# A change to a kernel

A Trainium2 kernel in Tile for eight cores. Each change is traced through the code before it is run; then its result is given, and at the end why.

## The inputs

From the reference program:

~~~python
D_MODEL = 1024
BATCH = 1
SEQ = 256
DEPTH = 1
DEC_BATCH = 1
DEC_SEQ = 1024
PAST_LEN = 128
GLA_HEADS = 4
GLA_DK = 64
GLA_DV = 128
GLA_QK_WIDTH = GLA_HEADS * GLA_DK
GLA_WIDTH = GLA_HEADS * GLA_DV
GLA_GATE_RANK = 16
GLA_GATE_TAU = 16.0
GLA_CHUNK = 64
RWKV_HEAD = 64
RWKV_WIDTH = D_MODEL - GLA_WIDTH
RWKV_HEADS = RWKV_WIDTH // RWKV_HEAD
RWKV_DECAY_RANK = 64
RWKV_AAA_RANK = 64
RWKV_GATE_RANK = 128
RWKV_GN_EPS = 64e-5
MIX_WIDTH = GLA_WIDTH + RWKV_WIDTH
GLA_SPLITS = (GLA_QK_WIDTH, GLA_QK_WIDTH, GLA_WIDTH, GLA_WIDTH, GLA_GATE_RANK, GLA_GATE_RANK)
RWKV_SPLITS = (RWKV_WIDTH, RWKV_WIDTH, RWKV_WIDTH, RWKV_DECAY_RANK, RWKV_DECAY_RANK, RWKV_AAA_RANK, RWKV_GATE_RANK)
GLA_COLS = sum(GLA_SPLITS)
RWKV_COLS = sum(RWKV_SPLITS)
IN_COLS = GLA_COLS + RWKV_COLS
D_FF = 2816
MEM_TOKENS = 256
MEM_HEADS = 4
MEM_HEAD_DIM = D_MODEL // MEM_HEADS
LN_EPS = 1e-5
DEEPNORM_ALPHA = (2.0 * DEPTH) ** 0.25
DEEPNORM_BETA = (8.0 * DEPTH) ** -0.25
~~~

The reference program's inputs, by name, type and shape, before any split over the cores:

~~~text
x_prompt: bfloat16 [1, 256, 1024]
x_sample: bfloat16 [1, 1024, 1024]
mem_prompt: bfloat16 [1, 256, 1024]
mem_sample: bfloat16 [1, 256, 1024]
ffn1_w_in: bfloat16 [1, 1024, 5632]
ffn1_w_out: bfloat16 [1, 2816, 1024]
ln_ffn1_g: bfloat16 [1, 1024]
ln_ffn1_b: bfloat16 [1, 1024]
mix_w_in: bfloat16 [1, 1024, 3424]
gla_gate_up_fwd: bfloat16 [1, 16, 256]
gla_gate_b_fwd: bfloat16 [1, 256]
gla_gate_up_bwd: bfloat16 [1, 16, 256]
gla_gate_b_bwd: bfloat16 [1, 256]
gla_norm_g: bfloat16 [1, 512]
rwkv_mu_prev: bfloat16 [1, 1856]
rwkv_mu_next: bfloat16 [1, 1856]
rwkv_w0_fwd: bfloat16 [1, 512]
rwkv_w_up_fwd: bfloat16 [1, 64, 512]
rwkv_w0_bwd: bfloat16 [1, 512]
rwkv_w_up_bwd: bfloat16 [1, 64, 512]
rwkv_a0: bfloat16 [1, 512]
rwkv_a_up: bfloat16 [1, 64, 512]
rwkv_g_up: bfloat16 [1, 128, 512]
rwkv_k_k: bfloat16 [1, 512]
rwkv_k_a: bfloat16 [1, 512]
rwkv_r_k: bfloat16 [1, 8, 64]
rwkv_lnx_g: bfloat16 [1, 512]
rwkv_lnx_b: bfloat16 [1, 512]
mix_w_out: bfloat16 [1, 1024, 1024]
ln_mix_g: bfloat16 [1, 1024]
ln_mix_b: bfloat16 [1, 1024]
mem_ln_g: bfloat16 [1, 1024]
mem_ln_b: bfloat16 [1, 1024]
ca_w_q: bfloat16 [1, 1024, 1024]
ca_w_kv: bfloat16 [1, 1024, 2048]
ca_w_o: bfloat16 [1, 1024, 1024]
ln_ca_g: bfloat16 [1, 1024]
ln_ca_b: bfloat16 [1, 1024]
ffn2_w_in: bfloat16 [1, 1024, 5632]
ffn2_w_out: bfloat16 [1, 2816, 1024]
ln_ffn2_g: bfloat16 [1, 1024]
ln_ffn2_b: bfloat16 [1, 1024]
~~~

## The kernel

This version passes the check below. Parts that the changes do not touch are left out, as marked.

~~~python
import math
import numpy as np
import ml_dtypes
from concourse import mybir
import concourse.bass as bass
from concourse.replica_groups import get_cc_xor_peer_info
ACT = mybir.ActivationFunctionType
ALU = mybir.AluOpType
BF = mybir.dt.bfloat16
F32 = mybir.dt.float32
HF = mybir.dt.float16
U16 = mybir.dt.uint16
P = 128
GROUPS = [list(range(8))]
ALPHA = 2.0 ** 0.25
NT = 164
NFF = 22
DECAY_SCALE = -math.exp(-0.5)
DUMP = None
def dump(name, ap):
    if DUMP is not None:
        DUMP(name, ap)
def input_shard_spec():
    return {}
def _consts():
    cols, parts, off = {}, [], 0
    def add(name, a):
        nonlocal off
        full = np.zeros((P, a.shape[1]), np.float32)
        full[: a.shape[0]] = a
        cols[name] = (off, a.shape[1])
        parts.append(full)
        off += a.shape[1]
    i = np.arange(P)
    r, c = i[:, None], i[None, :]
    add("ident", np.eye(P))
    add("ones1k", np.full((P, P), 1.0 / 1024))
    blk = (r // 64 == c // 64).astype(np.float32)
    add("blk64", blk)
# ... lines 40 to 46 left out
    strict = [(r < c).astype(np.float32), (r > c).astype(np.float32)]
    r3, c3 = np.arange(32)[:, None], np.arange(32)[None, :]
    incl3 = [(r3 <= c3) * 1.0, (r3 >= c3) * 1.0]
    strict3 = [(r3 < c3) * 1.0, (r3 > c3) * 1.0]
# ... lines 51 to 57 left out
    for l in range(7):
# ... lines 59 to 61 left out
        add(f"lv{l}_1", lo.T)
    return cols, np.concatenate(parts, 1).astype(ml_dtypes.bfloat16)
def kernel(tc, ins, outs):
    nc = tc.nc
    V, S, T, G = nc.vector, nc.scalar, nc.tensor, nc.gpsimd
    ccols, cdata = _consts()
    cdram = nc.inline_tensor(cdata, name="consts_tab")
    pm = np.ones((8, P, 2), np.float32)
    pm[0, :, 0] = 0
    pm[7, :, 1] = 0
    mdram = nc.inline_tensor(pm, name="edge_tab")
    pid = nc.sync.partition_id()
    pida = nc.scalar.partition_id()
    pidg = nc.gpsimd.partition_id()
    from contextlib import ExitStack
    es = ExitStack()
    with es:
        pool = es.enter_context(tc.sbuf_pool(name="main", bufs=1))
        wpool = es.enter_context(tc.sbuf_pool(name="wts", bufs=1))
        psp = es.enter_context(tc.psum_pool(name="ps", bufs=1))
        def ps(shape, dt=F32, tag="ps", bufs=8):
            return psp.tile(shape, dt, name="ps_" + tag, tag=tag, bufs=bufs)
        def sb(shape, dt, name, tag=None, bufs=1):
            return pool.tile(shape, dt, name=name, tag=tag or name, bufs=bufs)
        def wtile(shape, name):
            return wpool.tile(shape, BF, name=name, tag="w", bufs=5)
        def mm(out, lhsT, rhs, start=True, stop=True, **kw):
            T.matmul(out, lhsT, rhs, start=start, stop=stop, **kw)
        X, XP = ins["x_sample"][0], ins["x_prompt"][0]
        ct = sb([P, cdata.shape[1]], BF, "consts")
        nc.scalar.dma_start(out=ct[:, 0:P], in_=cdram[:, 0:P])
        xs = [sb([P, 1024], BF, f"xs{t}", tag=("sgS", "Tm")[t]) for t in range(2)]
        xp = [sb([36, 1024], BF, f"xp{t}", tag=("sgP", "TT")[t]) for t in range(2)]
        nc.sync.dma_start(out=xs[0][:], in_=X[bass.ds(pid * 128, 128), :])
        nc.sync.dma_start(out=xs[1][:], in_=X[bass.ds(((pid + 9 - 2 * (pid % 2)) % 8) * 128, 128), :])
        for t, (eng, q) in enumerate(((nc.scalar, pida), (nc.gpsimd, (pidg + 9 - 2 * (pidg % 2)) % 8))):
            eng.dma_start(out=xp[t][1:33, :], in_=XP[bass.ds(q * 32, 32), :])
            eng.dma_start(out=xp[t][0:1, :], in_=XP[bass.ds((q * 32 + 255) % 256, 1), :])
            eng.dma_start(out=xp[t][33:34, :], in_=XP[bass.ds((q * 32 + 32) % 256, 1), :])
            eng.dma_start(out=xp[t][34:35, :], in_=X[bass.ds((q * 128 + 1023) % 1024, 1), :])
            eng.dma_start(out=xp[t][35:36, :], in_=X[bass.ds((q * 128 + 128) % 1024, 1), :])
        nc.scalar.dma_start(out=ct[:, P:], in_=cdram[:, P:])
        def C(name):
            o, n = ccols[name]
            return ct[:, o : o + n]
        edge = sb([P, 2], F32, "edge")
        nc.scalar.dma_start(out=edge[:], in_=mdram[bass.ds(pida, 1), :, :].rearrange("o p c -> (o p) c"))
        def ffn_in_load(w, c):
            wt = wtile([P, 8, 2, 256], "win")
            for h in range(2):
                nc.sync.dma_start(
                    out=wt[:, :, h, :],
                    in_=w[:, h * 2816 + c * 256 : h * 2816 + (c + 1) * 256].rearrange("(k p) f -> p k f", p=P),
                )
            return wt
        ident = C("ident")
        identH = sb([P, P], HF, "identH")
        G.tensor_copy(identH[:], ident)
        va = sb([P, P], BF, "va")
        vb = sb([P, P], BF, "vb")
# ... lines 122 to 124 left out
        row = [0, 0]
        def vec(which, name, n=None):
            t = (va, vb)[which]
            ap = ins[name][tuple(slice(None) for _ in ins[name].shape)].flatten()
            n = n or ap.shape[0]
            k = n // P
            r0 = row[which]
            G.dma_start(out=t[r0 : r0 + k, :], in_=ap[0 : k * P].rearrange("(r c) -> r c", c=P))
            pcol[name] = (which, r0)
            row[which] += k
        for nme in ["ln_ffn1_g", "ln_ffn1_b", "mem_ln_g", "mem_ln_b", "ln_mix_g", "ln_mix_b", "ln_ca_g", "ln_ca_b",
                    "ln_ffn2_g", "ln_ffn2_b"]:
            vec(0, nme)
        for nme in ["rwkv_mu_prev", "rwkv_mu_next"]:
            ap = ins[nme][tuple(slice(None) for _ in ins[nme].shape)].flatten()
            r0 = row[1]
            G.dma_start(out=vb[r0 : r0 + 13, :], in_=ap[0:1664].rearrange("(r c) -> r c", c=P))
# ... lines 142 to 148 left out
        pvb = sb([P, P], F32, "pvb")
        def pv(name, k=0, n=1, rows=slice(0, P)):
            which, r0 = pcol[name]
            return (pva, pvb)[which][rows, r0 + k : r0 + k + n]
# ... lines 153 to 165 left out
        def ffn(w_in, w_out, xin, n, zout):
            hT = sb([P, NFF, NT], HF, "hT")
            for c in range(11):
                wt = ffn_in_load(w_in, c)
                pg = ps([P, 2, n])
                pu = ps([P, 2, n])
                for which, pp in ((0, pg), (1, pu)):
                    for j in range(2):
                        for k in range(8):
                            mm(pp[:, j, :], wt[:, k, which, j * P : (j + 1) * P], xin(k), k == 0, k == 7)
                sg = sb([P, 2, n], HF, "sg", bufs=2)
                S.activation(sg[:], pg[:], ACT.Silu)
                V.tensor_tensor(hT[:, 2 * c : 2 * c + 2, 0:n], sg[:], pu[:], ALU.mult)
            for c in range(4):
                po = ps([P, 2, n])
                wts = []
                for hh in range(2):
                    wt = wtile([P, 11, 256], "wout")
                    nc.sync.dma_start(out=wt[:], in_=w_out[hh * 1408 : hh * 1408 + 1408, c * 256 : c * 256 + 256].rearrange("(j p) f -> p j f", p=P))
                    wts.append(wt)
                for j2 in range(2):
                    for j in range(NFF):
                        mm(po[:, j2, :], wts[j // 11][:, j % 11, j2 * P : (j2 + 1) * P], hT[:, j, 0:n], j == 0, j == NFF - 1)
                if c == 0:
                    S.preload_act_table_set("natural_log_exp_and_others")
                zout(c, po)
        def layer_norm(z, n, g, b, out, eps):
            sq = sb([P, 8, NT], BF, "lnsq")
            for c in range(4):
                V.tensor_tensor(sq[:, 2 * c : 2 * c + 2, 0:n], z[:, 2 * c : 2 * c + 2, 0:n], z[:, 2 * c : 2 * c + 2, 0:n], ALU.mult)
            s1 = ps([P, n])
            s2 = ps([P, n])
            for k in range(8):
                mm(s1[:], C("ones1k"), z[:, k, 0:n], k == 0, k == 7)
            for k in range(8):
                mm(s2[:], C("ones1k"), sq[:, k, 0:n], k == 0, k == 7)
            mean = sb([P, NT], HF, "lnmean")
            msq = sb([P, NT], F32, "lnmsq")
            var = sb([P, NT], F32, "lnvar")
            rstd = sb([P, NT], HF, "lnrstd")
            V.tensor_copy(mean[:, 0:n], s1[:])
            S.activation(msq[:, 0:n], s1[:], ACT.Square)
            V.scalar_tensor_tensor(var[:, 0:n], s2[:], float(eps), msq[:, 0:n], ALU.add, ALU.subtract)
            V.tensor_scalar(var[:, 0:n], var[:, 0:n], float(eps), None, ALU.max)
            S.activation(var[:, 0:n], var[:, 0:n], ACT.Ln)
            S.activation(rstd[:, 0:n], var[:, 0:n], ACT.Exp, scale=-0.5)
            tt = sb([P, 8, NT], HF, "lnt", tag="lnsq")
            for c in range(4):
                sl = slice(2 * c, 2 * c + 2)
                V.tensor_tensor(tt[:, sl, 0:n], z[:, sl, 0:n], mean[:, 0:n].unsqueeze(1).broadcast_to([P, 2, n]), ALU.subtract)
                V.tensor_tensor(tt[:, sl, 0:n], tt[:, sl, 0:n], rstd[:, 0:n].unsqueeze(1).broadcast_to([P, 2, n]), ALU.mult)
                for k in range(2 * c, 2 * c + 2):
                    V.tensor_scalar(out(k), tt[:, k, 0:n], pv(g, k), pv(b, k), ALU.mult, ALU.add)
        mT = sb([P, 8, 512], HF, "mT", tag="sc")
        wkv = sb([P, 8, 256], BF, "wkv", tag="bkbd")
        kvmine = sb([P, 1024], HF, "kvmine", tag="Ps")
        memt = [sb([P, 1024], BF, f"memt{i}", tag=("Tm", "TT", "Xb", "Bt")[i]) for i in range(4)]
        def mem_load():
            for s4 in range(4):
                src = (ins["mem_prompt"], ins["mem_sample"])[s4 // 2][0]
                nc.sync.dma_start(out=memt[s4][:], in_=src[(s4 % 2) * P : (s4 % 2 + 1) * P, :])
            for hh in range(2):
                nc.sync.dma_start(
                    out=wkv[:, :, hh * P : (hh + 1) * P],
                    in_=ins["ca_w_kv"][0][:, bass.ds(hh * 1024 + pid * P, P)].rearrange("(k p) f -> p k f", p=P),
                )
        def params():
            for t, o in ((va, pva), (vb, pvb)):
                pt = ps([P, P], BF)
                T.transpose(pt[:], t[:], ident)
                V.tensor_copy(o[:], pt[:])
        mud = []
        def mu_diag():
            mp0, mn0 = pcol["rwkv_mu_prev"][1], pcol["rwkv_mu_next"][1]
            cmu = sb([P, 15], F32, "cmu")
            V.tensor_tensor(cmu[:], pvb[:, mp0 : mp0 + 15], pvb[:, mn0 : mn0 + 15], ALU.add)
            V.tensor_scalar(cmu[:], cmu[:], -1.0, 1.0, ALU.mult, ALU.add)
            for j, (t, o) in enumerate(((pvb, mp0), (cmu, 0), (pvb, mn0))):
                dg = sb([P, 15, P], HF, f"diag{j}", tag=("Xb", "WU", "Bt")[j])
                for i in range(15):
                    V.tensor_scalar(dg[:, i, :], identH[:], t[:, o + i : o + i + 1], None, ALU.mult)
                mud.append(dg)
        mag = sb([P, 4, 2], F32, "memag")
        def mem_stats(s4):
            st = sb([P, 2, 6], F32, "memst", bufs=2)
            for hh in range(2):
                V.bn_stats(st[:, hh, :], memt[s4][:, hh * 512 : (hh + 1) * 512])
            V.bn_aggr(mag[:, s4, :], st[:])
        def mem_rstd():
            V.tensor_scalar(mag[:, :, 1], mag[:, :, 1], 1e-5, None, ALU.add)
            S.activation(mag[:, :, 1], mag[:, :, 1], ACT.Ln)
            S.activation(mag[:, :, 1], mag[:, :, 1], ACT.Exp, scale=-0.5)
        def mem_trans(s4):
            mn = sb([P, 1024], HF, "memn", tag=("WU", "bk")[s4 % 2])
            V.tensor_scalar(mn[:], memt[s4][:], mag[:, s4, 0:1], mag[:, s4, 1:2], ALU.subtract, ALU.mult)
            pt = ps([P, 8, P], HF)
            for k in range(8):
                T.transpose(pt[:, k, :], mn[:, k * P : (k + 1) * P], identH[:])
            for k in range(8):
                V.tensor_scalar(mT[:, k, s4 * P : (s4 + 1) * P], pt[:, k, :], pv("mem_ln_g", k), pv("mem_ln_b", k), ALU.mult, ALU.add)
        def mem_kv():
            pk = ps([P, 512])
            for k in range(8):
                mm(pk[:], wkv[:, k, 0:P], mT[:, k, :], k == 0, k == 7)
            S.copy(kvmine[:, 0:512], pk[:])
            pk = ps([P, 4, P])
            for t4 in range(4):
                for k in range(8):
                    mm(pk[:, t4, :], mT[:, k, t4 * P : (t4 + 1) * P], wkv[:, k, P : 2 * P], k == 0, k == 7)
            S.copy(kvmine[:, 512:1024], pk[:].rearrange("p a b -> p (a b)"))
        par = pid % 2
        z1 = sb([P, 8, NT], HF, "z")
        zsend = sb([P, 8, NT], HF, "zsend", tag="bt")
        zrecv = sb([P, 8, NT], HF, "zrecv", tag="kt")
        hT1 = sb([P, 11, 2, NT], HF, "hT1", tag="hT")
        w_in, w_out = ins["ffn1_w_in"][0], ins["ffn1_w_out"][0]
        for c in range(6):
            nj = 2 if c < 5 else 1
            wt = wtile([P, 8, 2, 256], "win")
            for h in range(2):
                nc.sync.dma_start(
                    out=wt[:, :, h, 0 : nj * P],
                    in_=w_in[:, bass.ds(par * 1408 + (h * 2816 + c * 256), nj * P)].rearrange("(k p) f -> p k f", p=P),
                )
            if c == 2:
                mem_load()
            if c == 4:
                params()
            for j in range(nj):
                pg = ps([P, 2, NT])
                pu = ps([P, 2, NT])
                for which, pp in ((0, pg), (1, pu)):
                    for k in range(8):
                        mm(pp[:], wt[:, k, which, j * P : (j + 1) * P], xT[:, k, :, :], k == 0, k == 7)
                sg = sb([P, 2, NT], HF, "sg", bufs=2)
                S.activation(sg[:], pg[:], ACT.Silu)
                V.tensor_tensor(hT1[:, 2 * c + j, :, :], sg[:], pu[:], ALU.mult)
        S.preload_act_table_set("natural_log_exp_and_others")
        for s4 in range(4):
            mem_stats(s4)
        mem_rstd()
        for c in range(4):
            wt = wtile([P, 11, 256], "wout")
            nc.sync.dma_start(out=wt[:], in_=w_out[bass.ds(par * 1408, 1408), c * 256 : c * 256 + 256].rearrange("(j p) f -> p j f", p=P))
            for j2 in range(2):
                po = ps([P, 2, NT])
                for j in range(11):
                    mm(po[:], wt[:, j, j2 * P : (j2 + 1) * P], hT1[:, j, :, :], j == 0, j == 10)
                m = 2 * c + j2
                S.copy(zsend[:, m, :], po[:, 1, :])
                V.scalar_tensor_tensor(z1[:, m, :], po[:, 0, :], 0.5 / ALPHA, xT[:, m, 0, :], ALU.mult, ALU.add)
            if c:
                mem_trans(c - 1)
        with tc.collective(replica_groups=GROUPS, shared_outs=[zrecv[:]], sems=4, alternate_barrier_sems=True) as cc:
            for arm in tc.SwitchCoreId([mybir.EngineType.Pool], n=128):
                peer = get_cc_xor_peer_info(arm.logical, 1, node_id_4=arm.node_id_4)
                for c in range(4):
                    cs = slice(2 * c, 2 * c + 2)
                    cc.remote_dma(zrecv[:, cs, :], zsend[:, cs, :], remote_sem=cc.sems[c], pid=peer.peer_pid,
                                  routing_id=peer.peer_routing_id, dma_engine_mask=peer.peer_dma_mask)
            for c in range(4):
                cc.wait_inc(cc.sems[c], 16, acquire=[zrecv[:, 2 * c : 2 * c + 2, :]])
        mem_trans(3)
        mem_kv()
        for c in range(4):
            cs = slice(2 * c, 2 * c + 2)
            V.scalar_tensor_tensor(z1[:, cs, :], zrecv[:, cs, :], 0.5 / ALPHA, z1[:, cs, :], ALU.mult, ALU.add)
        x1T = sb([P, 8, NT], HF, "x1T")
        layer_norm(z1, NT, "ln_ffn1_g", "ln_ffn1_b", lambda k: x1T[:, k, :], 1e-5 / ALPHA ** 2)
        mu_diag()
        for col, e in ((0, 0), (130, 0), (129, 1), (163, 1)):
            V.tensor_scalar(x1T[:, :, col], x1T[:, :, col], edge[:, e : e + 1], None, ALU.mult)
        dump("x1T", x1T[:])
        def broadcast(dst, src, sems_name, **kw):
            with tc.collective(replica_groups=GROUPS, shared_outs=[dst], sems=1) as cc:
                (recv,) = cc.sems
                inc = cc.remote_dma_broadcast_einops(dst, src, remote_sem=recv, **kw)
                cc.wait_inc(recv, inc, acquire=[dst])
        mw = ins["mix_w_in"][0]
        def wload(src, c0, n):
            wt = wtile([P, 8, 512], "wmix")
            nc.sync.dma_start(out=wt[:, :, 0:n], in_=src[:, c0 : c0 + n].rearrange("(k p) f -> p k f", p=P))
            return wt
        wup = sb([P, 2, 512], BF, "wup")
        G.memset(wup[:], 0.0)
        G.dma_start(out=wup[0:64, 0, :], in_=ins["rwkv_w_up_fwd"][0])
        G.dma_start(out=wup[64:128, 1, :], in_=ins["rwkv_w_up_bwd"][0])
        w0 = sb([P, 2, 512], BF, "w0")
        G.memset(w0[:], 0.0)
        G.dma_start(out=w0[0:1, 0, :], in_=ins["rwkv_w0_fwd"][:, :])
        G.dma_start(out=w0[0:1, 1, :], in_=ins["rwkv_w0_bwd"][:, :])
        gup = sb([32, 2, 256], BF, "gup")
        G.memset(gup[:], 0.0)
        G.dma_start(out=gup[0:16, 0, :], in_=ins["gla_gate_up_fwd"][0])
        G.dma_start(out=gup[16:32, 1, :], in_=ins["gla_gate_up_bwd"][0])
        gb0 = sb([32, 2, 256], BF, "gb0")
        G.memset(gb0[:], 0.0)
        G.dma_start(out=gb0[0:1, 0, :], in_=ins["gla_gate_b_fwd"][:, :])
        G.dma_start(out=gb0[0:1, 1, :], in_=ins["gla_gate_b_bwd"][:, :])
        aup = sb([64, 512], BF, "aup")
        G.dma_start(out=aup[:], in_=ins["rwkv_a_up"][0])
        gateup = sb([P, 512], BF, "gateup")
        G.dma_start(out=gateup[:], in_=ins["rwkv_g_up"][0])
        def proj(pp, wt, c0, m):
            for k in range(8):
                mm(pp, wt[:, k, c0 : c0 + m], x1T[:, k, :], k == 0, k == 7)
        def shift(wt, c0, idx, m, n, out, out_p):
            pp = ps([m, n, NT])
            for j in range(n):
                proj(pp[:, j, :], wt, c0 + j * P, m)
            psb = sb([P, 2, NT], HF, "sh_p", bufs=3)
            S.copy(psb[0:m, 0:n, :], pp[:])
            pq = ps([m, n, 162])
            for j in range(n):
                for o in range(3):
                    mm(pq[:, j, :], mud[o][0:m, idx + j, 0:m], psb[0:m, j, o : o + 162], o == 0, o == 2)
            V.tensor_copy(out, pq[:, :, 0:128])
            V.tensor_copy(out_p, pq[:, :, 130:162])
        def shift1(wt, c0, idx, m, t):
            shift(wt, c0, idx, m, 1, t[:, 0:128].unsqueeze(1), t[:, 128:160].unsqueeze(1))
        S.preload_act_table_set("sigmoid_and_others")
        wt = wtile([P, 8, 512], "wmix")
        nc.sync.dma_start(out=wt[:, :, 0:32], in_=mw[:, 1536:1568].rearrange("(k p) f -> p k f", p=P))
        nc.sync.dma_start(out=wt[:, :, 32:352], in_=mw[:, 3104:3424].rearrange("(k p) f -> p k f", p=P))
        wdT = sb([P, 160], HF, "wdT")
        shift1(wt, 32, 12, P, wdT)
        adT = sb([64, 160], HF, "adT")
        shift1(wt, 160, 13, 64, adT)
        gdT = sb([P, 160], HF, "gdT")
        shift1(wt, 224, 14, P, gdT)
        ggT = sb([32, 160], HF, "ggT")
        pp = ps([32, NT])
        proj(pp[:], wt, 0, 32)
        S.copy(ggT[:, 0:128], pp[:, 1:129])
        S.copy(ggT[:, 128:160], pp[:, 131:163])
        S.activation(wdT[:], wdT[:], ACT.Tanh)
        S.activation(gdT[:], gdT[:], ACT.Sigmoid)
        sgS = sb([P, 2, 512], HF, "sgS")
        sgP = sb([P, 2, 512], HF, "sgP")
        G.memset(sgP[:], 0.0)
        for d in range(2):
            pp = ps([P, 512])
            mm(pp[:], wdT[:, 0:128], wup[:, d, :], True, False)
            mm(pp[:], C("row0"), w0[:, d, :], False, True)
            S.activation(sgS[:, d, :], pp[:], ACT.Sigmoid)
            pp = ps([32, 512])
            mm(pp[:], wdT[:, 128:160], wup[:, d, :], True, False)
            mm(pp[:], C("row0")[:, 0:32], w0[:, d, :], False, True)
            S.activation(sgP[0:32, d, :], pp[:], ACT.Sigmoid)
        aT = sb([P, 4, 160], HF, "aT")
        for i in range(4):
            pp = ps([P, 160])
            mm(pp[:], aup[:, i * P : (i + 1) * P], adT[:])
            S.activation(aT[:, i, :], pp[:], ACT.Sigmoid, bias=pv("rwkv_a0", i))
        gateT = sb([P, 4, 160], HF, "gateT")
        for i in range(4):
            pp = ps([P, 160])
            mm(pp[:], gateup[:, i * P : (i + 1) * P], gdT[:])
            V.tensor_copy(gateT[:, i, :], pp[:])
        def rw_block(c0, idx0, name):
            o = sb([P, 4, 160], HF, name)
            wt = wload(mw, 1568 + c0, 512)
            for i in (0, 2):
                shift(wt, i * P, idx0 + i, P, 2, o[:, i : i + 2, 0:128], o[:, i : i + 2, 128:160])
            return o
        ggn = sb([P, 4, 160], HF, "ggn")
        wt = wload(mw, 1024, 512)
        for i in range(4):
            pp = ps([P, NT])
            proj(pp[:], wt, i * P, P)
            sgm = sb([P, NT], HF, "sgm", bufs=2)
            S.activation(sgm[:], pp[:], ACT.Sigmoid)
            V.scalar_tensor_tensor(ggn[:, i, 0:128], pp[:, 1:129], pv("gla_norm_g", i), sgm[:, 1:129], ALU.mult, ALU.mult)
            V.scalar_tensor_tensor(ggn[:, i, 128:160], pp[:, 131:163], pv("gla_norm_g", i), sgm[:, 131:163], ALU.mult, ALU.mult)
        S.preload_act_table_set("natural_log_exp_and_others")
        laS = sb([P, 2, 256], HF, "laS")
        laP = sb([P, 2, 256], HF, "laP")
        G.memset(laP[:], 0.0)
        for src_, n, out_ in ((ggT[:, 0:128], 128, laS), (ggT[:, 128:160], 32, laP)):
            pp = ps([n, 2, 256])
            for d in range(2):
                mm(pp[:, d, :], src_, gup[:, d, :], True, False)
                mm(pp[:, d, :], C("row0")[0:32, 0:n], gb0[:, d, :], False, True)
            ab = sb([P, 2, 256], F32, "la_ab", bufs=2)
            S.activation(ab[0:n], pp[:], ACT.Abs)
            S.activation(ab[0:n], ab[0:n], ACT.Exp, scale=-1.0)
            S.activation(ab[0:n], ab[0:n], ACT.Ln, bias=1.0)
            V.scalar_tensor_tensor(out_[0:n], pp[:], 0.0, ab[0:n], ALU.min, ALU.subtract)
        krT = rw_block(512, 4, "krT")
        rT = rw_block(0, 0, "rT")
        kkT = sb([P, 4, 160], HF, "kkT")
        kq = sb([P, 4, 160], BF, "kq")
        for i in range(4):
            V.tensor_scalar(kkT[:, i, :], krT[:, i, :], pv("rwkv_k_k", i), None, ALU.mult)
        V.tensor_tensor(kq[:], kkT[:], kkT[:], ALU.mult)
        rn = sb([P, 4, 160], F32, "rn")
        for i in range(0, 4, 2):
            pp = ps([P, 2, 160])
            mm(pp[:], C("blk64"), kq[:, i : i + 2, :])
            V.tensor_scalar(rn[:, i : i + 2, :], pp[:], 1e-24, None, ALU.max)
        rnb = sb([P, 4, 160], F32, "rnb")
        S.activation(rn[:], rn[:], ACT.Ln, scale=2.0 ** 30)
        lnb = sb([P, 1], F32, "lnb")
        V.memset(lnb[:], 15.0 * math.log(2.0))
        S.activation(rnb[:], rn[:], ACT.Exp, scale=-0.5, bias=lnb[:])
        V.tensor_tensor(kkT[:], kkT[:], rnb[:], ALU.mult)
        k2T = sb([P, 4, 160], HF, "k2T")
        for i in range(4):
            ka1 = sb([P, 1], F32, "ka1", bufs=4)
            V.tensor_scalar(ka1[:], pv("rwkv_k_a", i), -1.0, 1.0, ALU.mult, ALU.add)
            V.tensor_scalar(k2T[:, i, :], aT[:, i, :], pv("rwkv_k_a", i), ka1[:], ALU.mult, ALU.add)
        V.tensor_tensor(k2T[:], k2T[:], krT[:], ALU.mult)
        nbT = sb([P, 4, 160], HF, "nbT")
        V.tensor_scalar(nbT[:], aT[:], -1.0, None, ALU.mult)
        V.tensor_tensor(nbT[:], nbT[:], kkT[:], ALU.mult)
        ar = sb([P, 2, 4, 2, 160], BF, "ar")
        bt = sb([P, 2, 4, 160], BF, "bt")
        kt = sb([P, 2, 4, 160], BF, "kt")
        rho = sb([P, 2, 4, 2], BF, "rho")
        for d in range(2):
            for i in range(4):
                pp = ps([P, 322])
                for which, (sg_, tri, o, n) in enumerate(((sgS, C(f"tri{d}"), 0, 128), (sgP, C(f"trip{d}"), 128, 32))):
                    l = sg_[:, d, i * P : (i + 1) * P]
                    mm(pp[:, o : o + n], l, tri[:, 0:n])
                    mm(pp[:, 160 + o : 160 + o + n], l, tri[:, n : 2 * n])
                    mm(pp[:, 320 + which : 321 + which], l, C("half")[:, 0:1])
                E = sb([P, 322], BF, "E", bufs=2)
                E2 = sb([P, 160], BF, "E2", bufs=2)
                S.activation(E[:], pp[:], ACT.Exp, scale=DECAY_SCALE)
                S.activation(E2[:], pp[:, 0:160], ACT.Exp, scale=-DECAY_SCALE)
                V.tensor_tensor(ar[:, d, i, 1, :], rT[:, i, :], E[:, 0:160], ALU.mult)
                V.tensor_tensor(ar[:, d, i, 0, :], kkT[:, i, :], E[:, 160:320], ALU.mult)
                V.tensor_tensor(bt[:, d, i, :], nbT[:, i, :], E2[:], ALU.mult)
                V.tensor_tensor(kt[:, d, i, :], k2T[:, i, :], E2[:], ALU.mult)
                V.tensor_copy(rho[:, d, i, :], E[:, 320:322])
        vT = rw_block(1024, 8, "vT")
        bon = sb([P, 4, 160], HF, "bon")
        V.tensor_tensor(kq[:], rT[:], k2T[:], ALU.mult)
        for i in range(4):
            V.tensor_scalar(bon[:, i, :], kq[:, i, :], pv("rwkv_r_k", i), None, ALU.mult)
        bonv = sb([P, 4, 160], HF, "bonv")
        for i in range(0, 4, 2):
            pp = ps([P, 2, 160])
            mm(pp[:], C("blk64"), bon[:, i : i + 2, :])
            V.tensor_tensor(bonv[:, i : i + 2, :], pp[:], vT[:, i : i + 2, :], ALU.mult)
        def plain_block(c0, name, scales):
            o = sb([P, 4, 160], HF, name)
            wt = wload(mw, c0, 512)
            for i in (0, 2):
                pp = ps([P, 2, NT])
                for j in range(2):
                    proj(pp[:, j, :], wt, (i + j) * P, P)
                S.mul(o[:, i : i + 2, 0:128], pp[:, :, 1:129], scales[i // 2])
                S.mul(o[:, i : i + 2, 128:160], pp[:, :, 131:163], scales[i // 2])
            return o
        qkT = plain_block(0, "qkT", (0.125, 1.0))
        vgT = plain_block(512, "vgT", (1.0, 1.0))
        sc = sb([P, 20, 4, P], HF, "sc")
        Tm = sb([P, 20, P], HF, "Tm")
        TT = sb([P, 20, P], HF, "TT")
        G.tensor_copy(Tm[:], ident.unsqueeze(1).broadcast_to([P, 20, P]))
        G.tensor_copy(TT[:], ident.unsqueeze(1).broadcast_to([P, 20, P]))
        def lvmask(l, d, n):
            return C(f"lv{l}_{d}").bitcast(U16).unsqueeze(1).broadcast_to([P, n, P])
        def half(ap, l, par):
            return ap.rearrange("p u (b q m) -> p u b q m", q=2, m=1 << l)[:, :, :, par, :]
        def lvh(l, d, par, n):
            v = C(f"lv{l}_{d}").bitcast(U16).rearrange("p (b q m) -> p b q m", q=2, m=1 << l)[:, :, par, :]
            return v.unsqueeze(1).broadcast_to([P, n, 64 >> l, 1 << l])
        def evac_scores(u, d, pp):
            dst = sc[:, u, :, :].rearrange("p a b -> p (a b)")
            V.copy_predicated(half(TT[:, u : u + 1, :], 0, 1 - d), lvh(0, 1 - d, 1 - d, 1), half(pp[:, 0:P].unsqueeze(1), 0, 1 - d))
            if u % 2 == 0:
                V.tensor_tensor(dst, pp[:], C(f"smask{d}"), ALU.mult)
            else:
                raw = sb([P, 512], F32, "scr", tag="la_ab", bufs=2)
                S.copy(raw[:], pp[:])
                G.tensor_tensor(dst, raw[:], C(f"smask{d}"), ALU.mult)
        for d in range(2):
            for h in range(8):
                i, hp = h // 2, h % 2
                hs = slice(hp * 64, hp * 64 + 64)
                pp = ps([P, 512])
                pv4 = pp[:].rearrange("p (x y c) -> p x y c", x=2, y=2)
# ... lines 551 to 553 left out
            for hp in range(2):
                hs = slice(hp * 64, hp * 64 + 64)
                pp = ps([P, 512])
                pv4 = pp[:].rearrange("p (x y c) -> p x y c", x=2, y=2)
                mm(pp[:], C("zeros")[hs, :], C("smask0")[hs, :], True, True)
                for i in range(4):
                    qs = slice(i * 32, i * 32 + 32)
                    mm(pv4[qs, :, 0, qs], bt[hs, d, i, 128:160], ar[hs, d, i, :, 128:160], False, True, skip_group_check=True, tile_position=(hp * 64, i * 32))
                    mm(pv4[qs, :, 1, qs], kt[hs, d, i, 128:160], ar[hs, d, i, :, 128:160], False, True, skip_group_check=True, tile_position=(hp * 64, i * 32))
                evac_scores(16 + d * 2 + hp, d, pp)
        Bt = sb([P, 20, P], BF, "Bt")
        bk = sb([P, 2, 16, 64], BF, "bk")
        vtok = sb([P, 8, 64], HF, "vtok")
        vpu = sb([P, 2, 64], HF, "vpu")
        bkbd = sb([P, 2, 4, 4, 64], BF, "bkbd")
# ... lines 569 to 579 left out
        pt = ps([P, 4, P], HF)
# ... lines 581 to 583 left out
        pt = ps([P, 6, P], BF)
# ... lines 585 to 598 left out
        def vunit(u):
            return vtok[:, u % 8, :] if u < 16 else vpu[:, u % 2, :]
# ... lines 601 to 611 left out
        for d in range(2):
            for i in range(2):
# ... lines 614 to 618 left out
                E = sb([P, 162], BF, "Eg", bufs=2)
# ... lines 620 to 647 left out
        pt = ps([P, 4, P], BF)
# ... lines 649 to 659 left out
        pt = ps([64, 2, P], BF)
# ... lines 661 to 671 left out
        Xb = sb([P, 20, P], HF, "Xb")
# ... lines 673 to 676 left out
            def tview(t):
                return t[:].rearrange("p u (b m) -> p u b m", m=1 << l)
# ... lines 679 to 710 left out
        WU = sb([P, 20, P], BF, "WU")
# ... lines 712 to 716 left out
        FS = 388
# ... lines 718 to 763 left out
        QT = sb([P, 8, 160], BF, "QT", tag="Bt")
# ... lines 765 to 774 left out
        pp = ps([P, 2, 4, 32])
# ... lines 776 to 823 left out
        py = ps([P, 4, P])
# ... lines 825 to 847 left out
        pop = ps([P, 4, 32])
# ... lines 849 to 898 left out
        def square_proj(w, src, evac):
            for c in range(2):
                wt = wload(w, c * 512, 512)
                for j2 in range(2):
                    pp = ps([P, 2, 160])
                    for j in range(2):
                        for k in range(8):
                            mm(pp[:, j, :], wt[:, k, (j2 * 2 + j) * P : (j2 * 2 + j + 1) * P], src[:, k, :], k == 0, k == 7)
                    evac(c * 4 + j2 * 2, pp)
        z2 = sb([P, 8, NT], HF, "z")
        def z_mix(k0, pp):
            V.scalar_tensor_tensor(z2[:, k0 : k0 + 2, 0:128], pp[:, :, 0:128], 1.0 / ALPHA, x1T[:, k0 : k0 + 2, 1:129], ALU.mult, ALU.add)
            V.scalar_tensor_tensor(z2[:, k0 : k0 + 2, 128:160], pp[:, :, 128:160], 1.0 / ALPHA, x1T[:, k0 : k0 + 2, 131:163], ALU.mult, ALU.add)
# ... lines 912 to 943 left out
        PT = sb([P, 4, 2, 160], HF, "PT", tag="ar")
# ... lines 945 to 949 left out
        pt = ps([P, 2, P], HF)
# ... lines 951 to 965 left out
        def z_ca(k0, pp):
            V.scalar_tensor_tensor(z3[:, k0 : k0 + 2, 0:160], pp[:], 1.0 / ALPHA, x2T[:, k0 : k0 + 2, :], ALU.mult, ALU.add)
# ... lines 968 to 972 left out
        def z_ffn2(c, po):
            V.scalar_tensor_tensor(z4[:, 2 * c : 2 * c + 2, 0:160], po[:], 0.5 / ALPHA, x3T[:, 2 * c : 2 * c + 2, :], ALU.mult, ALU.add)
# ... lines 975 to 979 left out
        pt = ps([P, 8, P], HF)
# ... lines 981 to 983 left out
        pt = ps([32, 8, P], HF)
# ... lines 985 to 988 left out
        yph = [wpool.tile([32, 4, 1024], BF, name=f"ypa{i}", tag="w", bufs=5) for i in range(2)]
# ... lines 990 to 1011 left out
~~~

## The check

Each version is built for the chip and then run in the instruction-level simulator with its race detector on. The run must end, and the outputs must be finite and agree with the reference within bounds. A version can fail by a data race, a semaphore race, a deadlock, NaN or inf, wrong values, a read of memory that it has not written, or a refusal by the build. The simulator fills memory that was never written with NaN and refuses most reads of bytes that still belong to an earlier tile. Tile gives a tile its slot at its first write; tiles of one tag take their slots in the order in which the code first writes them, while other ready work may be reordered; a deadlock over slots is found when the kernel is built.

## Change 1, to the kernel above

~~~diff
--- before.py
+++ after.py
@@ -72,7 +72,6 @@
     mdram = nc.inline_tensor(pm, name="edge_tab")
     pid = nc.sync.partition_id()
     pida = nc.scalar.partition_id()
-    pidg = nc.gpsimd.partition_id()
     from contextlib import ExitStack
     es = ExitStack()
     with es:
@@ -94,13 +93,12 @@
         xp = [sb([36, 1024], BF, f"xp{t}", tag=("sgP", "TT")[t]) for t in range(2)]
         nc.sync.dma_start(out=xs[0][:], in_=X[bass.ds(pid * 128, 128), :])
         nc.sync.dma_start(out=xs[1][:], in_=X[bass.ds(((pid + 9 - 2 * (pid % 2)) % 8) * 128, 128), :])
-        for t, (eng, q) in enumerate(((nc.scalar, pida), (nc.gpsimd, (pidg + 9 - 2 * (pidg % 2)) % 8))):
+        for t, (eng, q) in enumerate(((nc.scalar, pida), (nc.sync, (pid + 9 - 2 * (pid % 2)) % 8))):
             eng.dma_start(out=xp[t][1:33, :], in_=XP[bass.ds(q * 32, 32), :])
             eng.dma_start(out=xp[t][0:1, :], in_=XP[bass.ds((q * 32 + 255) % 256, 1), :])
             eng.dma_start(out=xp[t][33:34, :], in_=XP[bass.ds((q * 32 + 32) % 256, 1), :])
             eng.dma_start(out=xp[t][34:35, :], in_=X[bass.ds((q * 128 + 1023) % 1024, 1), :])
             eng.dma_start(out=xp[t][35:36, :], in_=X[bass.ds((q * 128 + 128) % 1024, 1), :])
-        nc.scalar.dma_start(out=ct[:, P:], in_=cdram[:, P:])
         def C(name):
             o, n = ccols[name]
             return ct[:, o : o + n]
@@ -191,36 +189,43 @@
                 zout(c, po)
         def layer_norm(z, n, g, b, out, eps):
             sq = sb([P, 8, NT], BF, "lnsq")
-            for c in range(4):
-                V.tensor_tensor(sq[:, 2 * c : 2 * c + 2, 0:n], z[:, 2 * c : 2 * c + 2, 0:n], z[:, 2 * c : 2 * c + 2, 0:n], ALU.mult)
             s1 = ps([P, n])
             s2 = ps([P, n])
-            for k in range(8):
-                mm(s1[:], C("ones1k"), z[:, k, 0:n], k == 0, k == 7)
+            for c in range(4):
+                sl = slice(2 * c, 2 * c + 2)
+                V.tensor_tensor(sq[:, sl, 0:n], z[:, sl, 0:n], z[:, sl, 0:n], ALU.mult)
+                for k in range(2 * c, 2 * c + 2):
+                    mm(s1[:], C("ones1k"), z[:, k, 0:n], k == 0, k == 7)
             for k in range(8):
                 mm(s2[:], C("ones1k"), sq[:, k, 0:n], k == 0, k == 7)
             mean = sb([P, NT], HF, "lnmean")
             msq = sb([P, NT], F32, "lnmsq")
             var = sb([P, NT], F32, "lnvar")
             rstd = sb([P, NT], HF, "lnrstd")
+            S.activation(msq[:, 0:n], s1[:], ACT.Square)
             V.tensor_copy(mean[:, 0:n], s1[:])
-            S.activation(msq[:, 0:n], s1[:], ACT.Square)
             V.scalar_tensor_tensor(var[:, 0:n], s2[:], float(eps), msq[:, 0:n], ALU.add, ALU.subtract)
             V.tensor_scalar(var[:, 0:n], var[:, 0:n], float(eps), None, ALU.max)
             S.activation(var[:, 0:n], var[:, 0:n], ACT.Ln)
             S.activation(rstd[:, 0:n], var[:, 0:n], ACT.Exp, scale=-0.5)
             tt = sb([P, 8, NT], HF, "lnt", tag="lnsq")
+            for c in range(2):
+                sl = slice(4 * c, 4 * c + 4)
+                V.tensor_tensor(tt[:, sl, 0:n], z[:, sl, 0:n], mean[:, 0:n].unsqueeze(1).broadcast_to([P, 4, n]), ALU.subtract)
             for c in range(4):
                 sl = slice(2 * c, 2 * c + 2)
-                V.tensor_tensor(tt[:, sl, 0:n], z[:, sl, 0:n], mean[:, 0:n].unsqueeze(1).broadcast_to([P, 2, n]), ALU.subtract)
                 V.tensor_tensor(tt[:, sl, 0:n], tt[:, sl, 0:n], rstd[:, 0:n].unsqueeze(1).broadcast_to([P, 2, n]), ALU.mult)
                 for k in range(2 * c, 2 * c + 2):
-                    V.tensor_scalar(out(k), tt[:, k, 0:n], pv(g, k), pv(b, k), ALU.mult, ALU.add)
+                    if k % 2:
+                        S.activation(out(k), tt[:, k, 0:n], ACT.Identity, scale=pv(g, k), bias=pv(b, k))
+                    else:
+                        V.tensor_scalar(out(k), tt[:, k, 0:n], pv(g, k), pv(b, k), ALU.mult, ALU.add)
         mT = sb([P, 8, 512], HF, "mT", tag="sc")
         wkv = sb([P, 8, 256], BF, "wkv", tag="bkbd")
         kvmine = sb([P, 1024], HF, "kvmine", tag="Ps")
         memt = [sb([P, 1024], BF, f"memt{i}", tag=("Tm", "TT", "Xb", "Bt")[i]) for i in range(4)]
         def mem_load():
+            nc.sync.dma_start(out=ct[:, P:], in_=cdram[:, P:])
             for s4 in range(4):
                 src = (ins["mem_prompt"], ins["mem_sample"])[s4 // 2][0]
                 nc.sync.dma_start(out=memt[s4][:], in_=src[(s4 % 2) * P : (s4 % 2 + 1) * P, :])
@@ -243,7 +248,7 @@
             for j, (t, o) in enumerate(((pvb, mp0), (cmu, 0), (pvb, mn0))):
                 dg = sb([P, 15, P], HF, f"diag{j}", tag=("Xb", "WU", "Bt")[j])
                 for i in range(15):
-                    V.tensor_scalar(dg[:, i, :], identH[:], t[:, o + i : o + i + 1], None, ALU.mult)
+                    G.tensor_scalar(dg[:, i, :], identH[:], t[:, o + i : o + i + 1], None, ALU.mult)
                 mud.append(dg)
         mag = sb([P, 4, 2], F32, "memag")
         def mem_stats(s4):
@@ -262,7 +267,11 @@
             for k in range(8):
                 T.transpose(pt[:, k, :], mn[:, k * P : (k + 1) * P], identH[:])
             for k in range(8):
-                V.tensor_scalar(mT[:, k, s4 * P : (s4 + 1) * P], pt[:, k, :], pv("mem_ln_g", k), pv("mem_ln_b", k), ALU.mult, ALU.add)
+                o = mT[:, k, s4 * P : (s4 + 1) * P]
+                if k % 2:
+                    S.activation(o, pt[:, k, :], ACT.Identity, scale=pv("mem_ln_g", k), bias=pv("mem_ln_b", k))
+                else:
+                    V.tensor_scalar(o, pt[:, k, :], pv("mem_ln_g", k), pv("mem_ln_b", k), ALU.mult, ALU.add)
         def mem_kv():
             pk = ps([P, 512])
             for k in range(8):
@@ -287,9 +296,16 @@
                     out=wt[:, :, h, 0 : nj * P],
                     in_=w_in[:, bass.ds(par * 1408 + (h * 2816 + c * 256), nj * P)].rearrange("(k p) f -> p k f", p=P),
                 )
-            if c == 2:
+            if c == 3:
+                for s4 in range(4):
+                    mem_stats(s4)
+                S.preload_act_table_set("natural_log_exp_and_others")
+                mem_rstd()
+                mu_diag()
+            if c == 5:
+                mem_trans(0)
+            if c == 1:
                 mem_load()
-            if c == 4:
                 params()
             for j in range(nj):
                 pg = ps([P, 2, NT])
@@ -301,9 +317,6 @@
                 S.activation(sg[:], pg[:], ACT.Silu)
                 V.tensor_tensor(hT1[:, 2 * c + j, :, :], sg[:], pu[:], ALU.mult)
         S.preload_act_table_set("natural_log_exp_and_others")
-        for s4 in range(4):
-            mem_stats(s4)
-        mem_rstd()
         for c in range(4):
             wt = wtile([P, 11, 256], "wout")
             nc.sync.dma_start(out=wt[:], in_=w_out[bass.ds(par * 1408, 1408), c * 256 : c * 256 + 256].rearrange("(j p) f -> p j f", p=P))
@@ -314,8 +327,8 @@
                 m = 2 * c + j2
                 S.copy(zsend[:, m, :], po[:, 1, :])
                 V.scalar_tensor_tensor(z1[:, m, :], po[:, 0, :], 0.5 / ALPHA, xT[:, m, 0, :], ALU.mult, ALU.add)
-            if c:
-                mem_trans(c - 1)
+            if c < 3:
+                mem_trans(c + 1)
         with tc.collective(replica_groups=GROUPS, shared_outs=[zrecv[:]], sems=4, alternate_barrier_sems=True) as cc:
             for arm in tc.SwitchCoreId([mybir.EngineType.Pool], n=128):
                 peer = get_cc_xor_peer_info(arm.logical, 1, node_id_4=arm.node_id_4)
@@ -325,17 +338,15 @@
                                   routing_id=peer.peer_routing_id, dma_engine_mask=peer.peer_dma_mask)
             for c in range(4):
                 cc.wait_inc(cc.sems[c], 16, acquire=[zrecv[:, 2 * c : 2 * c + 2, :]])
-        mem_trans(3)
-        mem_kv()
         for c in range(4):
             cs = slice(2 * c, 2 * c + 2)
             V.scalar_tensor_tensor(z1[:, cs, :], zrecv[:, cs, :], 0.5 / ALPHA, z1[:, cs, :], ALU.mult, ALU.add)
         x1T = sb([P, 8, NT], HF, "x1T")
         layer_norm(z1, NT, "ln_ffn1_g", "ln_ffn1_b", lambda k: x1T[:, k, :], 1e-5 / ALPHA ** 2)
-        mu_diag()
         for col, e in ((0, 0), (130, 0), (129, 1), (163, 1)):
             V.tensor_scalar(x1T[:, :, col], x1T[:, :, col], edge[:, e : e + 1], None, ALU.mult)
         dump("x1T", x1T[:])
+        mem_kv()
         def broadcast(dst, src, sems_name, **kw):
             with tc.collective(replica_groups=GROUPS, shared_outs=[dst], sems=1) as cc:
                 (recv,) = cc.sems
@@ -369,37 +380,54 @@
         def proj(pp, wt, c0, m):
             for k in range(8):
                 mm(pp, wt[:, k, c0 : c0 + m], x1T[:, k, :], k == 0, k == 7)
-        def shift(wt, c0, idx, m, n, out, out_p):
+        pending = []
+        def flush(keep=0):
+            while len(pending) > keep:
+                pending.pop(0)()
+        def shift(wt, c0, idx, m, n, out, out_p, then=None):
             pp = ps([m, n, NT])
             for j in range(n):
                 proj(pp[:, j, :], wt, c0 + j * P, m)
             psb = sb([P, 2, NT], HF, "sh_p", bufs=3)
             S.copy(psb[0:m, 0:n, :], pp[:])
-            pq = ps([m, n, 162])
-            for j in range(n):
-                for o in range(3):
-                    mm(pq[:, j, :], mud[o][0:m, idx + j, 0:m], psb[0:m, j, o : o + 162], o == 0, o == 2)
-            V.tensor_copy(out, pq[:, :, 0:128])
-            V.tensor_copy(out_p, pq[:, :, 130:162])
-        def shift1(wt, c0, idx, m, t):
-            shift(wt, c0, idx, m, 1, t[:, 0:128].unsqueeze(1), t[:, 128:160].unsqueeze(1))
+            def rest():
+                pq = ps([m, n, 162])
+                for j in range(n):
+                    for o in range(3):
+                        mm(pq[:, j, :], mud[o][0:m, idx + j, 0:m], psb[0:m, j, o : o + 162], o == 0, o == 2)
+                V.tensor_copy(out, pq[:, :, 0:128])
+                V.tensor_copy(out_p, pq[:, :, 130:162])
+                if then is not None:
+                    then()
+            flush()
+            pending.append(rest)
+        def shift1(wt, c0, idx, m, t, then=None):
+            shift(wt, c0, idx, m, 1, t[:, 0:128].unsqueeze(1), t[:, 128:160].unsqueeze(1), then)
         S.preload_act_table_set("sigmoid_and_others")
         wt = wtile([P, 8, 512], "wmix")
         nc.sync.dma_start(out=wt[:, :, 0:32], in_=mw[:, 1536:1568].rearrange("(k p) f -> p k f", p=P))
         nc.sync.dma_start(out=wt[:, :, 32:352], in_=mw[:, 3104:3424].rearrange("(k p) f -> p k f", p=P))
         wdT = sb([P, 160], HF, "wdT")
-        shift1(wt, 32, 12, P, wdT)
         adT = sb([64, 160], HF, "adT")
+        gdT = sb([P, 160], HF, "gdT")
+        ggT = sb([32, 160], HF, "ggT")
+        shift1(wt, 32, 12, P, wdT, lambda: S.activation(wdT[:], wdT[:], ACT.Tanh))
         shift1(wt, 160, 13, 64, adT)
-        gdT = sb([P, 160], HF, "gdT")
-        shift1(wt, 224, 14, P, gdT)
-        ggT = sb([32, 160], HF, "ggT")
+        shift1(wt, 224, 14, P, gdT, lambda: S.activation(gdT[:], gdT[:], ACT.Sigmoid))
         pp = ps([32, NT])
         proj(pp[:], wt, 0, 32)
         S.copy(ggT[:, 0:128], pp[:, 1:129])
         S.copy(ggT[:, 128:160], pp[:, 131:163])
-        S.activation(wdT[:], wdT[:], ACT.Tanh)
-        S.activation(gdT[:], gdT[:], ACT.Sigmoid)
+        ggn = sb([P, 4, 160], HF, "ggn")
+        wt = wload(mw, 1024, 512)
+        for i in range(4):
+            pp = ps([P, NT])
+            proj(pp[:], wt, i * P, P)
+            flush()
+            sgm = sb([P, NT], HF, "sgm", bufs=2)
+            S.activation(sgm[:], pp[:], ACT.Sigmoid)
+            V.scalar_tensor_tensor(ggn[:, i, 0:128], pp[:, 1:129], pv("gla_norm_g", i), sgm[:, 1:129], ALU.mult, ALU.mult)
+            V.scalar_tensor_tensor(ggn[:, i, 128:160], pp[:, 131:163], pv("gla_norm_g", i), sgm[:, 131:163], ALU.mult, ALU.mult)
         sgS = sb([P, 2, 512], HF, "sgS")
         sgP = sb([P, 2, 512], HF, "sgP")
         G.memset(sgP[:], 0.0)
@@ -428,15 +456,6 @@
             for i in (0, 2):
                 shift(wt, i * P, idx0 + i, P, 2, o[:, i : i + 2, 0:128], o[:, i : i + 2, 128:160])
             return o
-        ggn = sb([P, 4, 160], HF, "ggn")
-        wt = wload(mw, 1024, 512)
-        for i in range(4):
-            pp = ps([P, NT])
-            proj(pp[:], wt, i * P, P)
-            sgm = sb([P, NT], HF, "sgm", bufs=2)
-            S.activation(sgm[:], pp[:], ACT.Sigmoid)
-            V.scalar_tensor_tensor(ggn[:, i, 0:128], pp[:, 1:129], pv("gla_norm_g", i), sgm[:, 1:129], ALU.mult, ALU.mult)
-            V.scalar_tensor_tensor(ggn[:, i, 128:160], pp[:, 131:163], pv("gla_norm_g", i), sgm[:, 131:163], ALU.mult, ALU.mult)
         S.preload_act_table_set("natural_log_exp_and_others")
         laS = sb([P, 2, 256], HF, "laS")
         laP = sb([P, 2, 256], HF, "laP")
@@ -478,6 +497,18 @@
         nbT = sb([P, 4, 160], HF, "nbT")
         V.tensor_scalar(nbT[:], aT[:], -1.0, None, ALU.mult)
         V.tensor_tensor(nbT[:], nbT[:], kkT[:], ALU.mult)
+        def plain_block(c0, name, scales):
+            o = sb([P, 4, 160], HF, name)
+            wt = wload(mw, c0, 512)
+            for i in (0, 2):
+                pp = ps([P, 2, NT])
+                for j in range(2):
+                    proj(pp[:, j, :], wt, (i + j) * P, P)
+                flush()
+                S.mul(o[:, i : i + 2, 0:128], pp[:, :, 1:129], scales[i // 2])
+                S.mul(o[:, i : i + 2, 128:160], pp[:, :, 131:163], scales[i // 2])
+            return o
+        vT = rw_block(1024, 8, "vT")
         ar = sb([P, 2, 4, 2, 160], BF, "ar")
         bt = sb([P, 2, 4, 160], BF, "bt")
         kt = sb([P, 2, 4, 160], BF, "kt")
@@ -499,7 +530,7 @@
                 V.tensor_tensor(bt[:, d, i, :], nbT[:, i, :], E2[:], ALU.mult)
                 V.tensor_tensor(kt[:, d, i, :], k2T[:, i, :], E2[:], ALU.mult)
                 V.tensor_copy(rho[:, d, i, :], E[:, 320:322])
-        vT = rw_block(1024, 8, "vT")
+        qkT = plain_block(0, "qkT", (0.125, 1.0))
         bon = sb([P, 4, 160], HF, "bon")
         V.tensor_tensor(kq[:], rT[:], k2T[:], ALU.mult)
         for i in range(4):
@@ -509,17 +540,6 @@
             pp = ps([P, 2, 160])
             mm(pp[:], C("blk64"), bon[:, i : i + 2, :])
             V.tensor_tensor(bonv[:, i : i + 2, :], pp[:], vT[:, i : i + 2, :], ALU.mult)
-        def plain_block(c0, name, scales):
-            o = sb([P, 4, 160], HF, name)
-            wt = wload(mw, c0, 512)
-            for i in (0, 2):
-                pp = ps([P, 2, NT])
-                for j in range(2):
-                    proj(pp[:, j, :], wt, (i + j) * P, P)
-                S.mul(o[:, i : i + 2, 0:128], pp[:, :, 1:129], scales[i // 2])
-                S.mul(o[:, i : i + 2, 128:160], pp[:, :, 131:163], scales[i // 2])
-            return o
-        qkT = plain_block(0, "qkT", (0.125, 1.0))
         vgT = plain_block(512, "vgT", (1.0, 1.0))
         sc = sb([P, 20, 4, P], HF, "sc")
         Tm = sb([P, 20, P], HF, "Tm")
~~~

### Trace

1. The diff in order.
 - `pidg` is removed; the `xp[1]` loads move from gpsimd to sync, with `q` built from `pid`.
 - The load of `ct[:, P:]` moves from the scalar queue at the start into `mem_load`, on sync.
 - `layer_norm`: squares interleave with the `s1` matmuls; `Square` and the `mean` copy swap; subtraction runs in two halves of 4; odd `k` uses an `ACT.Identity`.
 - `mu_diag` uses `G.tensor_scalar`; `mem_trans` splits its evacuation between V and S.
 - FFN1 loop: `mem_load` and `params` at c == 1; `mem_stats`, `mem_rstd` and `mu_diag` at c == 3; `mem_trans(0)` at c == 5. Tags touched include Xb, WU, Bt, bkbd, Tm, TT, sc.
 - Output loop: `mem_trans(c + 1)` for c = 0, 1, 2; `mem_kv` goes after the edge masking.
 - `shift` defers its second half through `pending` and `flush`; the `ggn` block moves up.
 - `plain_block`, `vT` and `qkT` change places.

2. `xp[1]` on sync. The indices are the same expressions with `pid` from `nc.sync.partition_id()`, so the register belongs to the issuing engine. The tag is still "TT". For every core `(pid + 9 - 2*(pid%2)) % 8` gives the xor-1 peer: 0 gives 1, 1 gives 0. Closed.

3. Is any `ct[:, P:]` constant needed before c == 1? `params` transposes with `ident`, which is `ct[:, 0:P]`, loaded at the start. `identH` copies the same columns. The first printed use past P is `C("ones1k")` in `layer_norm`, which follows `mem_load` in code. Lines 153-165 are left out and are not guessed at.

4. `layer_norm`. `s1` still gets k = 0..7 in order, with start at 0 and stop at 7; c = 0 supplies k 0, 1 and c = 3 supplies k 6, 7. The interleaved squares write `sq`, not PSUM. `s1` and `s2` are separate tiles. The subtraction slices are 0:4 and 4:8, with broadcast shape [P, 4, n], and all eight planes are written before the multiplies. Identity with scale `pv(g, k)` and bias `pv(b, k)` computes the same affine, and per-partition pointer operands are legal on ScalarE. Closed.

5. `G.tensor_scalar(dg[:, i, :], identH[:], t[:, o + i : o + i + 1], ...)`: all operands are SBUF (`pvb`, `cmu`, `identH`), so the ban on GpSimd touching PSUM is not met. `pvb` is written by `params` at c == 1, two trips before `mu_diag` at c == 3. `cmu` is written inside `mu_diag` first. The data order is sound.

6. Slots for `mu_diag` at c == 3. The pool has one buffer for each of the tags below. The `memt` tags are ("Tm", "TT", "Xb", "Bt"), so `memt[2]` holds Xb and `memt[3]` holds Bt. The diagonal tags are ("Xb", "WU", "Bt"): `diag0` wants Xb, `diag1` WU, `diag2` Bt. `memn` uses ("WU", "bk")[s4 % 2]: `memn` for s4 = 0 and 2 wants WU.

 First-write order per tag after the change:
 - Xb: `memt[2]` (c == 1, DMA), then `diag0` (c == 3).
 - Bt: `memt[3]` (c == 1), then `diag2` (c == 3).
 - WU: `diag1` (c == 3), then `memn0` (c == 5), then `memn2` (output loop c = 1).

 Before the change `mu_diag()` stood after `mem_trans(3)`, so WU ran `memn0`, `memn2`, `diag1`, and every `memt` read lay ahead of the diagonals.

7. Can `diag0` get Xb at c == 3? The slot belongs to `memt[2]` until every accessor of `memt[2]` is done. Its accessors are the DMA, `mem_stats(2)` at c == 3, and `V.tensor_scalar(mn[:], memt[s4][:], ...)` in `mem_trans(2)`. That last call now stands at `if c < 3: mem_trans(c + 1)` with c = 1, after `mu_diag` in code. So `diag0`'s first write waits for `mem_trans(2)`.

 Might the scheduler bring `mem_trans(2)` forward? It uses different engine work (V), so reordering is conceivable, and its data (`memt[2]`, `mag`) are ready. It also needs a slot for `memn2`, tag WU.

8. Follow WU. `memn2` comes third in WU, after `diag1` and `memn0`. `memn0` can be placed only when `diag1` is released. `diag1` is `mud[1]`, and its readers are the matmuls in `rest()`:
 `mm(pq[:, j, :], mud[o][0:m, idx + j, 0:m], psb[0:m, j, o : o + 162], o == 0, o == 2)`.
 The last such reader belongs to the `vT` block, far later. For each `pq`, the o = 0 matmul reads `diag0`, and the o = 1 matmul accumulates on it in the same PSUM bytes. So a `diag1` reader cannot finish before `diag0` is written.

 The circle:
 - `diag0` write waits for release of `memt[2]`;
 - that waits for the `memn2` write;
 - that waits for WU, behind `memn0`, behind `diag1`'s release;
 - that waits for the shift matmuls;
 - those wait for `diag0`.

 No reordering breaks it, since tag order follows code order and every other link is data or release. Xb is decisive alone.

9. The same test on Bt: `diag2` waits for `memt[3]`, read by `mem_trans(3)` into `memn3`, tag bk. `memn1` and `memn3` use bk with no diagonal between them, so that tag is free. `mem_trans(3)` could be hoisted if the scheduler permits it. Bt alone is not a certain circle; the Xb/WU pair is.

 A correction to consider: could `memn0` beat `diag1` to WU, being on another engine? Tiles of one tag are first written in code order, and `mu_diag()` at c == 3 precedes `mem_trans(0)` at c == 5. Even in the opposite order, `memn2` still follows `diag1`, so the circle stands.

10. Deferred shifts. `wdT` is flushed at the `adT` shift, `adT` at the `gdT` shift, and `gdT` at the first `ggn` trip, all before `sgS`, `aT` and `gateT` read them. `krT`'s second half is flushed by `rT`'s first shift, before `kkT`. `rT`'s last is flushed by `vT`'s first shift, before `ar`. `vT`'s last is flushed by `qkT`'s first trip, before `bonv`. `sh_p` has three buffers and one is pending at most. Each closure binds its own `psb`, `out` and `then`, and `pq` is allocated inside the call. No lost write is seen.

11. `mem_trans` covers s4 = 0, then 1, 2, 3, so `mT` is complete before the later `mem_kv`. The Identity reads of HF PSUM by ScalarE are legal, and the outputs are in SBUF. No fault.

12. Weighing. The numerics, moved reads and engine operands hold. The move of `mu_diag` ahead of `mem_trans(2)` closes a slot circle through single-buffer tags Xb and WU, certain on every schedule and met at the build's slot allocation, before any simulated value. The forecast is a deadlock.

Verdict before the run: it deadlocks (chance of passing: 3 in 100).

### Result

The version deadlocked.

~~~text
concourse.bass_interp.DeadlockException: Deadlock detected!
Tile kvall_2300 (needed by I-2302, InstRemoteDMABroadcastHostgenTriggerAnt from kernel.py::351) is waiting for a slot of tag 'hT' of pool 'main' (bufs=1); all of that tag's slots are held by hT1_214.
Tile diag0_389 (needed by I-390, InstTensorScalarPtr from kernel.py::251) is waiting for a slot of tag 'Xb' of pool 'main' (bufs=1); all of that tag's slots are held by memt2_208.
Tile diag2_421 (needed by I-422, InstTensorScalarPtr from kernel.py::251) is waiting for a slot of tag 'Bt' of pool 'main' (bufs=1); all of that tag's slots are held by memt3_209.
Tile memn_527 (needed by I-528, InstTensorScalarPtr from kernel.py::265) is waiting for a slot of tag 'WU' of pool 'main' (bufs=1); all of that tag's slots are held by diag1_405.
Tile memn_696 (needed by I-697, InstTensorScalarPtr from kernel.py::265) is waiting for a slot of tag 'bk' of pool 'main' (bufs=1); all of that tag's slots are held by memn_598.
Tile Tm_2025 (needed by I-2027, InstTensorCopy from kernel.py::547) is waiting for a slot of tag 'Tm' (without tag= or offset=, a tile's tag is its name) of pool 'main' (bufs=1); all of that tag's slots are held by memt0_206.
Tile bkbd_2181 (needed by I-2182, InstMemset from kernel.py::589) is waiting for a slot of tag 'bkbd' (without tag= or offset=, a tile's tag is its name) of pool 'main' (bufs=1); all of that tag's slots are held by wkv_204.
Tile wmix_1388 (needed by I-1389, InstDMACopy from kernel.py::408) is waiting for a slot of tag 'w' of pool 'wts' (bufs=5); all of that tag's slots are held by win_524, wout_568, wout_617, wout_666, wout_715.
If the tiles on a line above must be live at the same time, raise bufs= for their tag or give some of them another tag.
Core 0, ins I-530, InstMatmult from kernel.py::268 deadlocked waiting for instruction I-528, InstTensorScalarPtr from kernel.py::265 to complete in instruction I-530
[cut]
~~~

## Trying a fix

Steps 6 to 9 found it: diag0_389 waits for memt2_208 in Xb, diag2_421 for memt3_209 in Bt, and memn_527 for diag1_405 in WU. The diagonals must follow the last mem_trans; directly after the exchange keeps them on GpSimd and ahead of layer_norm.

~~~diff
--- before.py
+++ after.py
@@ -302,5 +302,4 @@
                 S.preload_act_table_set("natural_log_exp_and_others")
                 mem_rstd()
-                mu_diag()
             if c == 5:
                 mem_trans(0)
@@ -339,4 +338,5 @@
             for c in range(4):
                 cc.wait_inc(cc.sems[c], 16, acquire=[zrecv[:, 2 * c : 2 * c + 2, :]])
+        mu_diag()
         for c in range(4):
             cs = slice(2 * c, 2 * c + 2)
~~~

All four mem_trans calls now precede the diagonals in code, so WU runs memn0, memn2, diag1, and memt2 and memt3 lose their last readers before Xb and Bt change hands. No tile grows. The remaining risk is a fault the deadlock hid: a constant past column 128 read in left-out lines before its later load, or another slot order behind the deferred shifts. The printed orders look sound, so a pass is likely. Chance of passing: 84 in 100.

The patched version passed the check.

The pass confirms that moving `mu_diag()` behind the last `mem_trans` removes the deadlock; the patched version was not run on a chip. It cures the fault and keeps the builds on GpSimd, but gives up their place at `c == 3`, beside FFN1. "The diagonals must follow the last mem_trans" is too strong: the circles need only that `diag1` comes after the `memn` of `mem_trans(2)` in WU, and `mem_trans(3)` uses bk. A place between `mem_trans(2)` and `mem_trans(3)`, or a tag of its own for `diag1`, space allowing, would by the same rule break them too; neither was run.

## Why change 1 failed

The deciding rule is Tile's: tiles of one tag are first written in code order, and a slot passes on only after its holder's last reader. A shorter circle than the trace's needs no Xb: the shift matmuls that release WU write `pq` under tag `ps`, which comes in code after the `pt` that `memn` 0 feeds. Before the change, `mu_diag()` stood after `mem_trans(3)`, which protected these lines.

On a chip. The build stops while the instructions are being ordered, so no program exists and nothing reaches a chip.

The trace in hindsight. The forecast was right. Step 8 decided it; its loop through `memt[2]` is real, though the shorter one through tag `ps` was missed.

Step 8's premise in "Xb is decisive alone" is wrong: without `diag1` on WU, `mem_trans(2)` would get its `memn`, finish with `memt[2]` and free Xb (not run). Step 9 errs in "so that tag is free": the message has a `memn` waiting for bk behind an earlier `memn`, whose transposes likely stand behind the `pt` of `memn` 0.

The failing run settles step 7's doubt about hoisting `mem_trans(2)`. Step 3 set aside left-out lines; the patched version keeps the later load of `ct[:, P:]` and passes.

To carry over. When a block that fills long-lived tiles is moved earlier, list for each tag with more tiles than slots the new code order of first writes, and check that the earlier tile's last reader does not need, through data or the order of another shared tag such as PSUM, work that waits for that slot.
